# A change to a kernel

A Trainium2 kernel in raw Bass. Each change is traced through the code before it is run; then its result is given, and at the end why.

## The inputs

From the reference program:

~~~python
D_MODEL = 1024
BATCH = 1
SEQ = 512
DEPTH = 2
N_A_LAYERS = DEPTH // 2
N_B_LAYERS = DEPTH - N_A_LAYERS
HEAD_DIM = 64
RWKV_HEADS = D_MODEL // HEAD_DIM
D_DECAY_LORA = max(32, int(round(1.8 * D_MODEL ** 0.5 / 32)) * 32)
D_AAA_LORA = max(32, int(round(1.8 * D_MODEL ** 0.5 / 32)) * 32)
D_MV_LORA = max(32, int(round(1.3 * D_MODEL ** 0.5 / 32)) * 32)
D_GATE_LORA = max(32, int(round(0.6 * D_MODEL ** 0.8 / 32)) * 32)
GN_EPS = 64e-5
N_Q_HEADS = D_MODEL // HEAD_DIM
N_KV_HEADS = 2
GROUP = N_Q_HEADS // N_KV_HEADS
WINDOW = 128
BLOCK = WINDOW
FFN_DIM = 4 * D_MODEL
RMS_EPS = 1e-6
DEPTH_2 = 1
CTX_LEN = 256
GRID_W = 64
RET_W = D_MODEL // 2
RET_HEADS = 4
RET_HEAD_DIM = RET_W // RET_HEADS
FOURIER_W = D_MODEL - RET_W
FOURIER_GROUPS = 4
FOURIER_GROUP_DIM = FOURIER_W // FOURIER_GROUPS
MIX_W = RET_W + FOURIER_W
IN_W = 4 * RET_W + FOURIER_W
D_FF = ((8 * D_MODEL // 3 + 127) // 128) * 128
CONV_WIDTH = 3
CHUNK = 128
ROPE_BASE = 10000.0
NORM_EPS = 1e-6
def setup_inputs(seed=0):
    out = dict(first_inputs(seed))
    for name, value in second_inputs(seed + 1).items():
        if name != "x":
            out[name + "_2"] = value
    return out
def setup_inputs(seed=0):
    import zlib
    import numpy as np
    out = dict(_drawn_inputs(seed))
    spreads = {}
    factors = {'a_w1': 8.0,
     'a_w2': 8.0,
     'a_gn_g': 5.183,
     'a_gn_b': 4.317,
     'kv_norm': 8.0,
     'k_gain': 8.0,
     'b_q_gain': 8.0,
     'b_sinks': 96.64,
     'b_ada_2': 2.683,
     'g_mix_pre_2': 2.745,
     'g_mix_post_2': 17.422,
     'g_ffn_pre_2': 3.058,
     'g_ffn_post_2': 17.031,
     'conv_b_2': 25.625}
    for name, (base, spread) in spreads.items():
        noise = np.random.default_rng([zlib.crc32(name.encode()), seed]).standard_normal(out[name].shape)
        drawn = base * np.exp(spread * noise) if base else spread * noise
        out[name] = __import__('jax').numpy.asarray(drawn.astype(out[name].dtype))
    for name, factor in factors.items():
        out[name] = (out[name] * factor).astype(out[name].dtype)
    return out
~~~

## The kernel

This version passes the check below. Parts that the changes do not touch are left out, as marked.

~~~python
import math
from contextlib import ExitStack, contextmanager
import numpy as np
import concourse.bass as bass
from concourse import mybir
F32 = mybir.dt.float32
F32R = mybir.dt.float32r
ALU = mybir.AluOpType
ACT = mybir.ActivationFunctionType
AX = mybir.AxisListType
P = 128
C = 1024
CB = C // P
# ... lines 14 to 27 left out
LEVELS = 5
HC = 64
NCH = T // HC
COLS = {}
def _columns():
    at = 0
# ... lines 34 to 53 left out
def constants():
# ... lines 55 to 63 left out
    level = [(tt // (4 << n) == ss // (4 << n)) & (tt // (2 << n) != ss // (2 << n)) & (tt > ss) for n in range(LEVELS)]
# ... lines 65 to 81 left out
    after = np.maximum(e, 0).astype(np.float32)
    before = np.maximum(-e, 0).astype(np.float32)
# ... lines 84 to 106 left out
        self.sem, self.name, self.book, self.n = sem, name, book, 0
# ... lines 108 to 115 left out
    def at(self, what, loop=None, ago=0):
        v = what if isinstance(what, int) else self.book[self.name, what] if "built" in self.book else self.book.get((self.name, what), 1)
        if loop is None:
            return v
        per = self.book.get((self.name, "per turn", loop.name), 1)
        return loop.i * per + (v - ago * per if (self.name, what) in self.book or isinstance(what, int) else 1)
# ... lines 122 to 136 left out
def program(nc, t, out, book):
    ctx = ExitStack()
    with ctx:
        KB = 1024
        base = 16640
        def at(name, kb, shape, dt=F32):
            return nc.alloc_sbuf_tensor_at(name, [P] + list(shape), dt, offset=base + int(kb * KB))
# ... lines 144 to 166 left out
        for owner, names in (
# ... lines 168 to 171 left out
        ):
            for n in names.split():
                s = Steps(sem(n), n, book)
                s.owner = owner
                STEP[n] = s
        @contextmanager
        def turns(eng, owner, name, n, units):
            mine = [s for s in STEP.values() if s.owner == owner]
# ... lines 180 to 255 left out
        E, E2 = ([at(f"{n}_{p}", kb + 2.03125 * p, [NCH, HC + 1]) for p in range(2)] for n, kb in (("E", 102.25), ("E2", 106.3125)))
# ... lines 257 to 273 left out
        FS = at("FS", 6.5, [CB, NCH])
# ... lines 275 to 363 left out
        def up_passes(eng, owner, stream, work):
# ... lines 365 to 368 left out
            with turns(eng, owner, "up", 4, 8) as lp:
# ... lines 370 to 388 left out
        DOWN = (4, 5, 6, 7, 0, 1, 2, 3)
        BY_POOL, ADDED = 5, (0, 1, 2, 5, 3, 6, 4, 7)
# ... lines 391 to 425 left out
        def _(sp):
# ... lines 427 to 463 left out
            sp.wait_ge(STEP["pe_rec"].sem, STEP["pe_rec"].at(("y", NCH // 2 - 2, 2 * CB - 1)))
# ... lines 465 to 467 left out
            sp.wait_ge(STEP["pe_rec"].sem, STEP["pe_rec"].at(("y", NCH // 2 - 1, 2 * CB - 1)))
# ... lines 469 to 536 left out
            for n in ADDED:
                m, owner = DOWN[n], STEP["pool_ret" if n < BY_POOL else "dve_ffn"]
                sp.wait_ge(owner.sem, owner.at(("out", m)))
# ... lines 540 to 542 left out
        def _(act):
# ... lines 544 to 641 left out
                    act.wait_ge(lin.sem, lin.at(("bank", v // 8, m)))
# ... lines 643 to 683 left out
            def score_copies(j):
                for job, dst in ((2, LL[j % 4][:]), (5, VT[j % 4][:]), (6, KT[:, :, tok(j)]), (7, BT[:, :, tok(j)])):
                    act.wait_ge(STEP["pe_score"].sem, STEP["pe_score"].at((j, job)))
                    act.activation(dst, pairs(PB[job][:]), ACT.Copy).then_inc(at_.sem, at_.step((j, job)))
            def inverse_copies(g):
                for lv in range(LEVELS):
                    if g == NCH // 2 - 1 and lv == VROOT_AT:
# ... lines 691 to 693 left out
                        act.wait_ge(STEP["pe_inv"].sem, STEP["pe_inv"].at(("q", g, lv, x)))
# ... lines 695 to 708 left out
            for g in range(NCH // 2 + 1):
                for j in (2 * g, 2 * g + 1):
                    if j < NCH:
# ... lines 712 to 714 left out
                if g < NCH // 2:
# ... lines 716 to 890 left out
                act.wait_ge(lin.sem, lin.at(("bank", "ctx", 2 * tb + 1)))
# ... lines 892 to 908 left out
                act.wait_ge(lin.sem, lin.at(("bank", "g", m)))
# ... lines 910 to 938 left out
                act.wait_ge(lin.sem, lin.at(("bank", "f", g)))
# ... lines 940 to 986 left out
                act.wait_ge(lin.sem, lin.at(("bank", "mx", m)))
                square_at("mx", m, PB[m][:])
            token_root("mx", PB[0], PB[1])
            for pos, kb in enumerate(ADDED):
                owner = prs if kb < BY_POOL else drt
                act.wait_ge(owner.sem, owner.at(("x", kb)))
# ... lines 993 to 1006 left out
                        act.wait_ge(lin.sem, lin.at(("bank", name, q, 2 * j + hf), loop))
# ... lines 1008 to 1021 left out
                act.wait_ge(lin.sem, lin.at(("bank", "down", m)))
# ... lines 1023 to 1025 left out
        def _(dve):
# ... lines 1027 to 1130 left out
            def decayed_rest(cb):
                p = cb % 2
                dve.tensor_tensor(pairs(RT[:, cb, :]), pairs(RT[:, cb, :]), E[p][:, :, 1:HC + 1], ALU.mult).then_inc(dp.sem, dp.step())
                dve.tensor_tensor(FS[:, cb, 0:NCH - 1].unsqueeze(2), E[p][:, 0:NCH - 1, HC:HC + 1], E2[p][:, 1:NCH, 0:1], ALU.mult).then_inc(dp.sem, dp.step())
# ... lines 1135 to 1165 left out
            def score_masks(j):
                for job, dst, mask in ((0, GBZ[j % 4][:, 0:4, :], "gz"), (1, GBZ[j % 4][:, 4:8, :], "gz"),
                                       (3, GKM[j % 4][:, 0:4, :], "gm"), (4, GKM[j % 4][:, 4:8, :], "gm")):
                    dve.wait_ge(STEP["pe_score"].sem, STEP["pe_score"].at((j, job)))
                    dve.tensor_tensor(dst, quad(PB[job][:]), four(mask), ALU.mult).then_inc(ds.sem, ds.step((j, job)))
# ... lines 1171 to 1175 left out
            def inverse_sums(g):
# ... lines 1177 to 1179 left out
                for lv in range(LEVELS):
                    for x in range(2):
                        z = GBZ[(2 * g + x) % 4][:, :, HC:P]
                        dve.wait_ge(STEP["pe_inv"].sem, STEP["pe_inv"].at(("z", g, lv, x)))
                        dve.tensor_tensor(z, z, pairs(PB[2 + x][:]), ALU.add).then_inc(di.sem, di.step(("z", g, lv, x)))
                        if lv < LEVELS - 1:
                            dve.wait_ge(di.sem, di.at(("z", g, lv, x)))
                            dve.transpose(TI[x][:], z).then_inc(di.sem, di.step(("t", g, lv + 1, x)))
                    if g == NCH // 2 - 1 and lv in VINV_AT:
                        early_inverse(VINV_AT.index(lv))
            def recurrence_sums(g):
                for i in range(2 * CB + 2):
                    if i < 2 * CB:
                        n, cb = divmod(i, CB)
                        j = 2 * g + n
                        if j < NCH - 1:
# ... lines 1196 to 1204 left out
                    if i >= 2:
                        n, cb = divmod(i - 2, CB)
                        j = 2 * g + n
                        if j < NCH - 1:
# ... lines 1209 to 1211 left out
            for g in range(NCH // 2 + 1):
                for j in (2 * g, 2 * g + 1):
                    if j < NCH:
# ... lines 1215 to 1217 left out
                if g < NCH // 2:
# ... lines 1219 to 1261 left out
                    dve.wait_ge(lin.sem, lin.at(("bank", stage, m), loop))
# ... lines 1263 to 1341 left out
                        dve.wait_ge(lin.sem, lin.at(("bank", nm + "up", m), lp))
# ... lines 1343 to 1381 left out
            dve.wait_ge(lin.sem, lin.at(("bank", "kv", 0)))
            dve.tensor_tensor(KF[:], PB[1][:], RS[:], ALU.mult).then_inc(dk.sem, dk.step("kf"))
            dve.wait_ge(lin.sem, lin.at(("bank", "kv", 1)))
# ... lines 1385 to 1395 left out
                    dve.wait_ge(lin.sem, lin.at(("bank", "q", cb)))
# ... lines 1397 to 1520 left out
                dve.wait_ge(lin.sem, lin.at(("bank", "qk", m)))
# ... lines 1522 to 1527 left out
                dve.wait_ge(lin.sem, lin.at(("bank", "v", tb)))
# ... lines 1529 to 1663 left out
        def _(pe):
# ... lines 1665 to 1810 left out
                            lin.sem, lin.step(("bank", v // 8, m), ("turn", v), ("used", u)))
# ... lines 1812 to 1819 left out
            dsc, atk = STEP["dve_score"], STEP["act_tok"]
            din, ain, drc, arc = STEP["dve_inv"], STEP["act_inv"], STEP["dve_rec"], STEP["act_rec"]
            LAST = 2 * CB - 1
            for cb in range(CB):
                pe.matmul(PB[cb][:], spread_of(selt, cb), RKS[rows_of(cb), :], start=True, stop=True).then_inc(pp.sem, pp.step(("bonus", cb)))
            def score_freed(j, job):
                if j == 0:
                    pe.wait_ge(dp.sem, dp.at(("bonus", job)))
                if j % 2 == 1:
                    if job in (0, 1, 3, 4):
                        pe.wait_ge(dsc.sem, dsc.at((j - 1, job)))
                    else:
                        pe.wait_ge(atk.sem, atk.at((j - 1, job)))
                elif j > 0:
                    g = j // 2
                    if job < 2:
                        pe.wait_ge(ain.sem, ain.at(("q", g - 1, LEVELS - 1, job)))
                    elif job < 4:
                        pe.wait_ge(din.sem, din.at(("z", g - 1, LEVELS - 1, job - 2)))
                    elif g < 2:
                        if job == 4:
                            pe.wait_ge(dsc.sem, dsc.at((j - 1, job)))
                        else:
                            pe.wait_ge(atk.sem, atk.at((j - 1, job)))
                    elif job < 6:
                        pe.wait_ge(drc.sem, drc.at(("s", j - 3, CB - 6 + job)))
                    else:
                        pe.wait_ge(arc.sem, arc.at(("y", g - 2, LAST - 7 + job)))
            def scores(j):
                for job in range(8):
                    score_freed(j, job)
                    for a in range(4) if job in (0, 1, 3, 4) else range(CB):
                        for h in range(2):
                            hs = head(h)
                            if job in (0, 1, 3, 4):
                                cb = a + 4 * (job % 3)
                                mm = pe.matmul(PB[job][hs, chunk(a)], (BT if job < 2 else KT)[hs, cb, tok(j)], RA[hs, :, cb, tok(j)], start=True, stop=True)
                            elif job == 2:
                                mm = pe.matmul(PB[job][hs, tok(a)], AT[hs, a, tok(j)], BT[hs, a, tok(j)], start=True, stop=True)
                            else:
                                mm = pe.matmul(PB[job][hs, tok(a)], (V, KT, BT)[job - 5][hs, a, tok(j)], (centre if job == 5 else half_of("lvl4id", 1))[hs, :], start=True, stop=True)
                    mm.then_inc(ps.sem, ps.step((j, job)))
            def early_sums(half):
                if half == 0:
                    pe.wait_ge(arc.sem, arc.at(("y", NCH // 2 - 2, LAST)))
                for cb in range(4 * half, 4 * half + 4):
                    mm = pe.matmul(PB[7][rows_of(cb), 0:EARLY], sums_of(cb), KT[:, cb, 0:EARLY], start=half == 0, stop=half == 1)
                mm.then_inc(pg.sem, pg.step(("early", half)))
            def inverse(g):
                for lv in range(LEVELS):
                    if g == NCH // 2 - 1 and lv - 1 in VAR_AT:
                        early_sums(VAR_AT.index(lv - 1))
                    for x in range(2):
                        j = 2 * g + x
                        pe.wait_ge(STEP["pool_score"].sem, STEP["pool_score"].at(("lm", j, lv)))
                        if lv > 0:
                            pe.wait_ge(din.sem, din.at(("z", g, lv - 1, x)))
                        elif g == 0:
                            pe.wait_ge(dsc.sem, dsc.at((1, x)))
                        else:
                            pe.wait_ge(arc.sem, arc.at(("w", g - 1, LAST - 1 + x)))
                        for cb in range(CB):
                            for h in range(2):
                                hs = head(h)
                                mm = pe.matmul(PB[x][hs, tok(cb)], LM[x][lv % 2][hs, cb, :], GBZ[j % 4][hs, cb, HC:P], start=True, stop=True)
                        mm.then_inc(pi.sem, pi.step(("q", g, lv, x)))
                    for x in range(2):
                        pe.wait_ge(ain.sem, ain.at(("q", g, lv, x)))
                        pe.wait_ge(din.sem, din.at(("t", g, lv, x)))
                        if lv == 0:
                            if g > 0:
                                pe.wait_ge(drc.sem, drc.at(("u", g - 1, LAST - 1 + x)))
                            elif x == 0:
                                pe.wait_ge(atk.sem, atk.at((1, 2)))
                            else:
                                pe.wait_ge(dsc.sem, dsc.at((1, 3)))
                        for cb in range(CB):
                            for h in range(2):
                                hs = head(h)
                                mm = pe.matmul(PB[2 + x][hs, tok(cb)], TI[x][hs, cb, :], QS[x][hs, cb, :], start=True, stop=True)
                        mm.then_inc(pi.sem, pi.step(("z", g, lv, x)))
# ... lines 1901 to 1915 stand in the diff
                        pe.wait_ge(drc.sem, drc.at(("s", j - 1, cb) if j > 0 else "s0"))
                        if i >= 2:
                            pe.wait_ge(arc.sem, arc.at(("w", g, i - 2)))
                        for h in range(2):
                            pe.matmul(PB[p][head(h), 0:HD], AT[head(h), cb, tok(j)], SM[j % 2][head(h), cb, :], start=True, stop=False)
                        for h in range(2):
                            mm = pe.matmul(PB[p][head(h), 0:HD], GKM[j % 4][head(h), cb, HC:P], VT[j % 4][head(h), cb, :], start=False, stop=True)
                        mm.then_inc(pr.sem, pr.step(("w", g, i)))
# ... lines 1924 to 1929 stand in the diff
                        for h in range(2):
                            mm = pe.matmul(PB[2 + q][head(h), 0:HD], GBZ[j % 4][head(h), cb, HC:P], WB[q][head(h), :], start=True, stop=True)
                        mm.then_inc(pr.sem, pr.step(("u", g, i - 1)))
# ... lines 1933 to 1938 stand in the diff
                                pe.wait_ge(drc.sem, drc.at(("s", 2 * g + (i - 4) // CB, (i - 4) % CB)))
                            for h in range(2):
                                pe.matmul(PB[4 + p][head(h), 0:HD], BT[head(h), cb, tok(j)], UB[p][head(h), :], start=True, stop=False)
                            for h in range(2):
                                mm = pe.matmul(PB[4 + p][head(h), 0:HD], KT[head(h), cb, tok(j)], VT[j % 4][head(h), cb, :], start=False, stop=True)
                            mm.then_inc(pr.sem, pr.step(("s", g, i - 2)))
                        if i >= 4:
                            pe.wait_ge(arc.sem, arc.at(("y", g, i - 4)))
                        for h in range(2):
                            pe.matmul(PB[6 + p][head(h), 0:HD], SM[j % 2][head(h), cb, :], RT[head(h), cb, tok(j)], start=True, stop=False)
                        for h in range(2):
                            pe.matmul(PB[6 + p][head(h), 0:HD], UB[p][head(h), :], GBZ[j % 4][head(h), cb, 0:HC], start=False, stop=False)
                        for h in range(2):
                            mm = pe.matmul(PB[6 + p][head(h), 0:HD], VT[j % 4][head(h), cb, :], GKM[j % 4][head(h), cb, 0:HC], start=False, stop=True)
                        mm.then_inc(pr.sem, pr.step(("y", g, i - 2)))
            for g in range(NCH // 2 + 1):
                for j in (2 * g, 2 * g + 1):
                    if j < NCH:
                        scores(j)
                if g > 0:
                    recurrence(g - 1)
                if g < NCH // 2:
                    inverse(g)
            pe.drain().then_inc(phase, 1)
            pe.wait_ge(phase, phase_done("pe"))
            for cb in range(CB):
                mm = pe.matmul(PB[7][rows_of(cb), EARLY:T], sums_of(cb), KT[:, cb, EARLY:T], start=cb < 4, stop=cb >= 4)
            mm.then_inc(pg.sem, pg.step("var"))
            dg = STEP["dve_gn"]
            idle_work(4, PB[0])
            pe.wait_ge(dg.sem, dg.at("gni"))
            for i in range(2):
                for q in range(4):
                    mm = pe.matmul(PB[4 * i + q][:], spread_of(selg, 4 * i + q), KNI[rows_of(q), :], start=True, stop=True)
                mm.then_inc(pg.sem, pg.step(("bc", i)))
            dmlp = STEP["dve_mlp"]
            def wide(u0, mh, ml, stage, loop=None, ready=None, free=None, zero=None, late=(), after=None, order=range(CB)):
                banks = [m for m in late if isinstance(m, int)]
                def block_(k, m):
                    if k == 0 and free is not None:
                        owner, value = (free[0], free[1](m)) if isinstance(free, tuple) else (free[m][0], free[m][0].at(free[m][1]))
                        pe.wait_ge(owner.sem, value)
                    if k == 0 and m == 0 and zero is not None:
                        pe.wait_ge(zero[0].sem, zero[0].at(zero[1], loop))
                    product(PB[m][:], u0 + k, chunk(m), mh[:, order[k], :], ml[:, order[k], :], k == 0, k == CB - 1).then_inc(
                        lin.sem, lin.step(("bank", stage, m), ("used", u0 + k)))
                for k in range(CB):
                    if ready is not None:
                        owner, what = ready if isinstance(ready, tuple) else ready[k]
                        pe.wait_ge(owner.sem, owner.at((*what, order[k] % 4 if isinstance(ready, list) else k), loop))
                    pe.wait_ge(w_lo, turn(u0 + k + 1, loop))
                    for m in (*range(1, CB), 0) if k == 0 and zero is not None else range(CB):
                        if not (k < 3 and m in banks):
                            block_(k, m)
                        if after is not None and (k, m) in after:
                            after[k, m]()
                    if k == 2:
                        for m in late:
                            if isinstance(m, int):
                                for k2 in range(3):
                                    block_(k2, m)
                            else:
                                m()
            pad, prt, pf = (STEP["pe_" + n] for n in ("ada", "ret", "four"))
            aad, art, af = (STEP["act_" + n] for n in ("ada", "ret", "four"))
            dad, drt, df, dff = (STEP["dve_" + n] for n in ("ada", "ret", "four", "ffn"))
            dmo = STEP["dve_mod"]
            def mlp(layer, u0, name, prev):
                def rooted():
                    pe.wait_ge(STEP["act_norm"].sem, STEP["act_norm"].at(("root", name)))
                def work(tag, u, lp):
                    nm = name + tag
                    if tag == "a":
                        wide(u, inh, inl, nm + "up", lp, ready=(STEP["dve_norm"], ("lo", name)), free=(x_sum, lambda m: x_done(prev, m)),
                             late=(rooted, 0), after={(0, 7): lambda: sums4(name, PB[0], range(4)), (1, 7): lambda: sums4(name, PB[0], range(4, CB)),
                                                      (2, 4): lambda: total(name, PB[0])})
                    else:
                        wide(u, inh, inl, nm + "up", lp, free=(x_sum, lambda m: turn_before(x_sum, lambda g: ("x", name + g, m), tag, lp)))
                    evicted = (dmlp, lambda m: dmlp.at(("r", nm, m), lp))
                    if layer == 1:
# ... lines 2019 to 2051 left out
                            lin.sem, lin.step(("bank", "kv", m), ("used", UKV + j)))
# ... lines 2053 to 2058 left out
                    lin.sem, lin.step(("bank", stage, m), ("used", u)))
# ... lines 2060 to 2174 left out
                            lin.sem, lin.step(("bank", "ctx", 2 * tb + hf), ("used", UCTX + k)))
# ... lines 2176 to 2200 left out
                        lin.sem, lin.step(("bank", "v", tb)))
# ... lines 2202 to 2205 left out
                        lin.sem, lin.step(("bank", "g", m), ("used", UIN + 8 + k)))
# ... lines 2207 to 2226 left out
                            lin.sem, lin.step(("bank", "f", g), ("used", UIN + 16 + j)))
# ... lines 2228 to 2337 left out
                                lin.sem, lin.step(("bank", s.name, s.q, m), ("used", s.u0 + k2)))
# ... lines 2339 to 2349 left out
                        lin.sem, lin.step(("bank", "down", m), ("used", UF + 44 + k)))
# ... lines 2351 to 2355 left out
        def _(pool):
# ... lines 2357 to 2371 left out
            def prepare(j):
                for job in (0, 1):
                    pool.wait_ge(STEP["dve_score"].sem, STEP["dve_score"].at((j, job)))
                z = GBZ[j % 4][:, :, HC:P]
                pool.tensor_tensor(z, z, every(half_of("lvl4id", 1)), ALU.add).then_inc(pc.sem, pc.step(("z0", j)))
            def level_masks(g):
                for lv in range(LEVELS):
                    for x in range(2):
# ... lines 2380 to 2383 left out
                            pool.wait_ge(STEP["pe_inv"].sem, STEP["pe_inv"].at(("q", g, lv - 2, x)))
                        elif g > 0:
                            pool.wait_ge(STEP["pe_inv"].sem, STEP["pe_inv"].at(("q", g - 1, LEVELS - 1 - (LEVELS - 1 - lv) % 2, x)))
                        pool.tensor_tensor(LM[x][lv % 2][:], LL[j % 4][:], level(lv), ALU.mult).then_inc(pc.sem, pc.step(("lm", j, lv)))
            for g in range(NCH // 2):
# ... lines 2389 to 2479 left out
~~~

## The check

Each version is built for the chip and then run in the instruction-level simulator with its race detector on. The run must end, and the outputs must be finite and agree with the reference within bounds. A version can fail by a data race, a semaphore race, a deadlock, NaN or inf, wrong values, a read of memory that it has not written, or a refusal by the build. The simulator fills memory that was never written with NaN and refuses most reads of bytes that still belong to an earlier tile. The race detector takes semaphore waits and drains, with what follows from them, as order. Queue order serves between TensorE's matmuls and transposes, except in the row-tile case below; on another engine it does not order a compute instruction's write after an earlier compute instruction's read, whatever the distance. It also counts as data races, when nothing orders them, two engines on one PSUM bank and 32-partition quadrant, reads included; two matmuls from different row tiles of one tiling mode into one bank and quadrant; and two Pool instructions in which different Q7 cores both read or both write the same 16 partitions, the cores being counted from each operand's start partition. A wait on an engine's compute instruction covers its earlier compute instructions. Most reads of SBUF or PSUM bytes last written under another tensor's name are refused, padding included.

## Change 1, to the kernel above

~~~diff
--- before.py
+++ after.py
@@ -1901,15 +1901,21 @@
             def recurrence(g):
                 if g == NCH // 2 - 1:
                     pe.wait_ge(STEP["act_gn"].sem, STEP["act_gn"].at("early root"))
-                for x in range(2):
-                    pe.wait_ge(din.sem, din.at(("z", g, LEVELS - 1, x)))
-                    pe.wait_ge(atk.sem, atk.at((2 * g + x, 7)))
-                    pe.wait_ge(dsc.sem, dsc.at((2 * g + x, 4)))
-                if g + 1 < NCH // 2:
-                    pe.wait_ge(dsc.sem, dsc.at((2 * g + 3, 4)))
-                    pe.wait_ge(atk.sem, atk.at((2 * g + 3, 7)))
+                def bank_left(job):
+                    if g + 1 < NCH // 2:
+                        owner = dsc if job in (0, 1, 3, 4) else atk
+                        pe.wait_ge(owner.sem, owner.at((2 * g + 3, job)))
                 for i in range(2 * CB + 2):
                     p = i % 2
+                    if i == 0:
+                        for x in range(2):
+                            pe.wait_ge(din.sem, din.at(("z", g, LEVELS - 1, x)))
+                    if i % CB == 0 and i < 2 * CB:
+                        x = i // CB
+                        pe.wait_ge(atk.sem, atk.at((2 * g + x, 7)))
+                        pe.wait_ge(dsc.sem, dsc.at((2 * g + x, 4)))
+                    if i < 2:
+                        bank_left(i)
                     if i < 2 * CB:
                         n, cb = divmod(i, CB)
                         j = 2 * g + n
@@ -1924,6 +1930,8 @@
                     if 1 <= i <= 2 * CB:
                         n, cb = divmod(i - 1, CB)
                         j, q = 2 * g + n, (i - 1) % 2
+                        if i < 3:
+                            bank_left(1 + i)
                         pe.wait_ge(arc.sem, arc.at(("w", g, i - 1)))
                         if i >= 3:
                             pe.wait_ge(drc.sem, drc.at(("u", g, i - 3)))
@@ -1933,6 +1941,9 @@
                     if i >= 2:
                         n, cb = divmod(i - 2, CB)
                         j = 2 * g + n
+                        if i < 4:
+                            bank_left(2 + i)
+                            bank_left(4 + i)
                         pe.wait_ge(drc.sem, drc.at(("u", g, i - 2)))
                         if j < NCH - 1:
                             if i >= 4:
~~~

### Trace

1. The diff, hunk by hunk.
 - Hunk 1: the block of waits before the loop of `recurrence(g)` goes. In its place come `bank_left(job)`, the `din` waits at `i == 0`, the `atk`/`dsc` waits for chunk 2g+x at `i % CB == 0 and i < 2 * CB`, and `bank_left(i)` for i < 2.
 - Hunk 2: in the "u" part, `bank_left(1 + i)` for i < 3. Banks 2 and 3.
 - Hunk 3: in the "s"/"y" part, `bank_left(2 + i)` and `bank_left(4 + i)` for i < 4. Banks 4 to 7.
 - Semaphores touched: `dve_score`, `act_tok`, `dve_inv`, all waited on by TensorE. No instruction, increment or buffer is added.

2. Names in the new waits. `bank_left` picks `dsc if job in (0, 1, 3, 4) else atk`. DVE's `score_masks` steps `ds.step((j, job))` for jobs 0, 1, 3, 4, and ACT's `score_copies` steps `at_.step((j, job))` for 2, 5, 6, 7. Each of the eight keys therefore exists, and each is stepped by the engine that reads that bank. Chunk 2g+3 exists when g+1 < NCH//2.

3. Does each bank get its wait before its first write by `recurrence(g)`? PE's order is `scores(2g+2)`, `scores(2g+3)`, `recurrence(g)`, so the last writer of PB[job] before the recurrence is `scores(2g+3)`, read by (2g+3, job). By hand:
 - i=0: p=0, `bank_left(0)`, then "w" into PB[0]. No "u", no "s".
 - i=1: p=1, `bank_left(1)`, "w" into PB[1]. In "u", q=(1-1)%2=0, `bank_left(2)`, then PB[2].
 - i=2: "w" into PB[0] again, behind `arc.at(("w", g, 0))`. "u": q=1, `bank_left(3)`, PB[3]. "s"/"y": p=0, `bank_left(4)` and `bank_left(6)`, then PB[4] and PB[6].
 - i=3: "u" into PB[2], where `i >= 3` waits drc u(g,0). "s"/"y": p=1, `bank_left(5)` and `bank_left(7)`, then PB[5] and PB[7].
 - i=4: PB[4] and PB[6] are guarded by drc s and `arc.at(("y", g, 0))`, as printed.
 The eight banks match their eight waits, each ahead of the matmul into it. An access by another engine to a bank not yet released is to a different bank, and the Trainium skill's page on PSUM says the collision is by bank and quadrant, so overlap there is harmless.

4. Earlier readers of those banks, from chunk 2g+2 or from `inverse(g)`. `scores(2g+3)` itself goes through `score_freed` with j odd, which waits (j-1, job) on the reader. `scores(2g+2)` waits for ain q(g, LEVELS-1) on banks 0 and 1 and din z(g, LEVELS-1) on banks 2 and 3. The chain into each bank is unbroken.

5. The last group, g = NCH//2 - 1, where `bank_left` does nothing. Who last read banks 4 to 7? `scores(2g+1)` wrote them, and the readers are dsc (2g+1, 4) and atk (2g+1, 5..7). The old block waited for these before i=0. Now the x=1 waits come at i=8, while PB[4] and PB[6] are written at i=2. Is that a bank conflict? For bank 4: at i=0 PE waits `din.at(("z", g, LEVELS - 1, x))`. DVE issues `score_masks` for 2g and 2g+1 before `inverse_sums(g)`, so that wait covers dsc (2g+1, 4), by the check's rule that a wait on an engine's compute instruction covers its earlier compute instructions. For banks 5 to 7: `inverse(g)` on PE already waited `ain.at(("q", g, lv, x))`. ACT's printed loop visits its chunks 2g and 2g+1 ahead of its `if g < NCH // 2` part. The bodies there (712 to 714, 716 on) are left out, but `score_copies(j)` takes the loop's j and `inverse_copies(g)` its g. The layout mirrors DVE's and PE's. So ain q of group g follows atk (2g+1, 7), and the late wait at i=8 is redundant.

6. Banks 0 to 3 in the last group. The "z" matmuls follow a wait for ain q on banks 0 and 1, including the last level, and din z of the last level is waited for at i=0. Bank 7 was also used by `early_sums`; the wait on `act_gn` "early root" still stands ahead of the loop.

7. Data read by the recurrence. From i=0 on chunk 2g needs GKM (dsc 3, 4), VT (atk 5), KT and BT (atk 6, 7) and GBZ. `atk (2g, 7)` and `dsc (2g, 4)` cover the first four, and GBZ's z half is covered by din z. Chunk 2g+1 is first read at i=8 by "w", where j=2g+1, behind the x=1 waits at the same i; "u" reaches it at i=9, "s"/"y" at i=10. In a middle trip, i=5, everything is chunk 2g. At i=16 and 17 no new wait fires, and the chunk is still 2g+1, already released.

8. Did other engines lean on PE's old early knowledge? By the end of i=3 the new code has waited for dsc (2g+3, 4) and atk (2g+3, 7), so anything after is as before; only w(g,0..2), u(g,0..1) and s/y(g,0) carry less. Consumers of w and u: the "u" matmuls read WB and the "s" and "y" matmuls read UB, whose previous readers are matmuls earlier on PE. The Trainium skill's TensorE page states that matmuls start and complete in program order. s(g,0) and y(g,0) already carry dsc 4 at i=2, and lack only atk 7 of chunk 2g+3. If the y copies go into KT, which the later `sums_of(cb), KT[...]` suggests, they touch tok(j) of chunk 2g or 2g+1, while (2g+3, 6) writes tok(2g+3): disjoint columns. The bodies of ACT's y copies are left out.

9. SP's two waits on `("y", ..., 2 * CB - 1)` are at the end of a recurrence, where PE's knowledge equals the old.

10. Deadlock. Each wait is one the old code made at or before this point, or one covered by it: (2g+3, 0), (2g+3, 1) and (2g+3, 3) precede (2g+3, 4) on DVE, and 2, 5, 6 precede 7 on ACT. DVE's printed loop visits its chunks ahead of the `if g < NCH // 2` part. Waits moved later cannot close a new cycle, since nothing issued earlier on PE now depends on more.

11. Semaphores and matmul legality. Each wait is on a count stepped by a single in-order owner. No increment moved, so recorded values hold. Operands, start/stop flags and row tiles are unchanged; `head(h)` serves both the contraction rows and the output partitions, so the two halves write different quadrants.

12. Weighing. No fault was found. The riskiest new access is the last group's write of PB[6] at i=2, before the atk wait for chunk 2g+1; `pe.wait_ge(ain.sem, ain.at(("q", g, lv, x)))` in `inverse(g)` closes it, and for PB[4] the din wait at i=0 does. What remains is the left-out ACT and DVE recurrence lines. The forecast is a pass.

Verdict before the run: it passes the check (chance of passing: 93 in 100).

### Result

The version passed the check. It also gave the right result on a Trainium2 chip.

## Why change 1 passed

A near version failed with a data race:

~~~text
PsumBankConflict: PSUM bank conflict (core 0): PE WRITE(bank3) and the earlier DVE READ(bank3) both use PSUM bank 3, partitions 0-31, and nothing orders them: the earlier instruction is DVE instruction #524 and engine PE is only synchronized with DVE instructions through #523.
Prior Instruction I-5406 : DVE TensorTensor wait:S[pe_inv]>=80 out=[dt.float32@GBZ3_156_set+64:[[1024, 128], [128, 8], [1, 64]]] in=[dt.float32@GBZ3_156_set+64:[[1024, 128], [128, 8], [1, 64]], dt.float32@bank3_set:[[512, 128], [1, 512]]] op=AluOpType.add  update:S[dve_inv]++1
[cut]
~~~

From that version to this one:

~~~diff
--- before.py
+++ after.py
@@ -1908,7 +1908,9 @@
                 for i in range(2 * CB + 2):
                     p = i % 2
+                    if i == 0:
+                        for x in range(2):
+                            pe.wait_ge(din.sem, din.at(("z", g, LEVELS - 1, x)))
                     if i % CB == 0 and i < 2 * CB:
                         x = i // CB
-                        pe.wait_ge(din.sem, din.at(("z", g, LEVELS - 1, x)))
                         pe.wait_ge(atk.sem, atk.at((2 * g + x, 7)))
                         pe.wait_ge(dsc.sem, dsc.at((2 * g + x, 4)))
~~~

The place that could most easily have broken is the last group's "u" write into bank 3. That bank is PB[2 + q] with q=(i-1)%2=1, first written at i=2. Its previous reader is DVE's last-level add of x=1, which reads `pairs(PB[2 + x][:])`.

For earlier groups, `scores(2g+2)` already waits for `("z", g, LEVELS - 1, job - 2)` on banks 2 and 3. The last group has no such scores and `bank_left` does nothing there, so only the `din` waits of both x at `i == 0` keep the order.

The near version waited for x at `i % CB == 0`, so x=1 came only at i=8, six trips after the write. Its message fits: `pe_inv` rises 2+2 per level, 20 per group over five levels, so 80 is the end of group 3, the last. GBZ3 is (2*3+1)%4=3, so the read is x=1's. PE was ordered through DVE #523, likely the x=0 add, and the unordered read is #524.

The deciding rule is in the message and in the Trainium skill's page on PSUM: two engines on one bank and quadrant must be ordered, reads included. The kernel before the change had both waits ahead of the loop, and change 1 keeps both at `i == 0`.

The trace in hindsight. Step 6 decided it with "din z of the last level is waited for at i=0".

Step 5 is false: "`scores(2g+1)` wrote them". `recurrence(g-1)` writes banks 4 to 7 afterwards, so their readers are drc s and arc y of g-1, and for bank 7 then the `act_gn` "early root" that reads `early_sums`. For banks 6 and 7, `early_sums` waits for `("y", NCH // 2 - 2, LAST)`; for 4 and 5 the `din` waits serve if DVE's left-out order mirrors PE's.

Step 8 is false in "s/y(g,0) carry less". PE's wait for arc w(g,0) at i=1 already covers atk (2g+3, 7), since ACT's `score_copies(2g+3)` come before its `recurrence_copies(g)`, and `bank_left(4)` gives dsc (2g+3, 4) at i=2, so only w(g,0..2) and u(g,0..1) carry less.

Step 12 inherits step 5's reader for PB[6]; the near run shows PB[3] as the exposed bank.

Steps 5, 8 and 10 lean on left-out ACT or DVE lines; the pass settles those doubts for this run.

To carry over. When waits move from ahead of a software-pipelined loop into it, find for each PSUM bank the first trip that writes it and the last reader on another engine. Do this separately for the last group, where the next group's guards are missing.
